# Gated retention layer followed by a differential attention layer, 1024 tokens

A Trainium2 kernel in Tile, and a series of changes to it. Each change is traced through the code, then its result is given.

The kernel runs two layers over 1024 tokens held as eight chunks of 128. Layer A walks 64 units (eight heads by eight chunks): TensorE forms the QKV and gate products, `rotate` applies the rotary tables, `score` and `combine` form the chunked retention with a running state `U`, and the gated result goes to `ogd`. Then `prep`, `gemm0`, `gemm1` and `fin1` apply the output projection, norm and residual, and the second layer runs differential attention by `scores`, `turn` and `values` before its own projection. Most products split each operand into a high and a low part and use three matmuls. Buffers come from tagged slot pools in SBUF and PSUM, and the framework derives all semaphores from the reads and writes of tiles.

## The inputs

The reference program's inputs, by name, type and shape:

~~~text
x: float32 [1, 1024, 1024]
pre_norm: float32 [2, 1024]
post_norm: float32 [2, 1024]
w_in_a: float32 [1, 1024, 6144]
w_out_a: float32 [1, 2048, 1024]
kv_norm: float32 [1024]
w_kv: float32 [1024, 2048]
w_in_b: float32 [1, 1024, 2048]
lam_q1: float32 [1, 64]
lam_k1: float32 [1, 64]
lam_q2: float32 [1, 64]
lam_k2: float32 [1, 64]
sub_norm_b: float32 [1, 128]
w_out_b: float32 [1, 1024, 1024]
~~~

## The kernel

This version passes the check below.

~~~python
import math
from contextlib import ExitStack
from itertools import islice
import numpy as np
import concourse.bass as bass
import concourse.tile as tile
from concourse import mybir
from concourse._compat import with_exitstack
from concourse.masks import make_identity
F32 = mybir.dt.float32
F32R = mybir.dt.float32r
AF = mybir.ActivationFunctionType
ALU = mybir.AluOpType
AX = mybir.AxisListType
P = 128
D = 1024
S = 1024
NC = S // P
NS = D // P
H = 8
DV = 256
EPS = 1e-6
LAM_INIT = 0.8 - 0.6 * math.exp(-0.3 * 1)
NEG = -3.0e38
def f32(ap):
    return ap.bitcast(F32)
@with_exitstack
def yoco_kernel(ctx: ExitStack, tc: tile.TileContext, a: dict):
    nc = tc.nc
    const = ctx.enter_context(tc.tile_pool(name="const", bufs=1))
    sb = ctx.enter_context(tc.tile_pool(name="sb", bufs=1))
    dram = ctx.enter_context(tc.tile_pool(name="dram", bufs=1, space=bass.MemoryType.DRAM))
    psum = ctx.enter_context(tc.tile_pool(name="psum", bufs=1, space=bass.MemoryType.PSUM))
    ogd = dram.tile([S, 2 * D], F32, name="ogd")
    y0d = dram.tile([S, D], F32, name="y0d")
    x2d = dram.tile([S, D], F32, name="x2d")
    og2d = dram.tile([S, D], F32, name="og2d")
    gd = dram.tile([S, D], F32, name="gd")
    uid = iter(range(1 << 30))
    BUFS = {"x": 4, "w": 12, "wa": 4, "st": 4, "k": 6, "v": 3, "m": 48, "u": 3}
    def sbuf(tag, shape, dt, nm):
        return sb.tile(shape, dt, name=f"{nm}_{next(uid)}", tag=tag, bufs=BUFS[tag])
    def xt(shape, nm, dt=F32R):
        return sbuf("x", shape, dt, nm)
    def wt(shape, nm, dt=F32R):
        return sbuf("w", shape, dt, nm)
    def wta(shape, nm, dt=F32R):
        return sbuf("wa", shape, dt, nm)
    def st_(shape, nm):
        return sbuf("st", shape, F32, nm)
    def kt(shape, nm, dt=F32):
        return sbuf("k", shape, dt, nm)
    def sm(n):
        return sbuf("m", [P, n], F32, "m")
    PB = {"g": 2, "s2": 2, "s": 2}
    def ps(tag, n=512):
        return psum.tile([P, n], F32, name=f"p{tag}_{next(uid)}", tag=tag, bufs=PB[tag])
    gains = const.tile([P, 25], F32, name="gains")
    g_pre0, g_pre1, g_kv, g_sub = gains[:, 0:8], gains[:, 8:16], gains[:, 16:24], gains[:, 24:25]
    ident = const.tile([P, P], F32, name="ident")
    mhalf = const.tile([P, 4], F32, name="mhalf")
    rstd = const.tile([P, NC], F32, name="rstd")
    def split(hi, lo, src, scale=None):
        if scale is None:
            nc.scalar.activation(hi, src, AF.Copy)
            nc.vector.tensor_tensor(out=lo, in0=src, in1=f32(hi), op=ALU.subtract)
        else:
            nc.scalar.activation(hi, src, AF.Copy, scale=scale)
            nc.vector.scalar_tensor_tensor(
                out=lo, in0=src, scalar=scale, in1=f32(hi), op0=ALU.mult, op1=ALU.subtract
            )
    def mm3(out, ops, first=True, last=True):
        n = 3 * len(ops)
        i = 0
        for lh, ll, rh, rl in ops:
            for l, r in ((lh, rh), (lh, rl), (ll, rh)):
                nc.tensor.matmul(out, l, r, start=(first and i == 0), stop=(last and i == n - 1))
                i += 1
    def rsqrt(out, in_, mul, add, n=1):
        t = sm(n)
        nc.vector.tensor_scalar(out=t, in0=in_, scalar1=mul, scalar2=add, op0=ALU.mult, op1=ALU.add)
        nc.gpsimd.tensor_tensor(out=out, in0=t, in1=mhalf[:, 0:n], op=ALU.pow)
    tabA = const.tile([P, 2 * S], F32, name="tabA", tag="tab")
    cosA = tabA[:, 0 : NC * 64].rearrange("p (c d) -> p c d", c=NC)
    ssinA = tabA[:, NC * 64 : NC * 192].rearrange("p (c e d) -> p c e d", c=NC, e=2)
    mask = tabA[:, 1536:1664]
    avec, svec, s2vec = (tabA[:, o : o + NC * H].rearrange("p (c h) -> p c h", c=NC) for o in (1664, 1728, 1792))
    dvs = tabA[:, 1856 : 1856 + 2 * H].rearrange("p (a h) -> p a h", a=2)
    xT = [[xt([P, NS, 512], f"xT{th}{hl}") for hl in range(2)] for th in range(2)]
    def load_x(c, parts=1):
        th, o = c // 4, (c % 4) * P
        n = NS // parts
        st = st_([P, NS, P], "stx")
        for i in range(parts):
            sl = slice(i * n, (i + 1) * n)
            nc.sync.dma_start(st[:, sl], a["xT"][c, :, sl])
            split(xT[th][0][:, sl, o : o + P], xT[th][1][:, sl, o : o + P], st[:, sl])
    def stats_x(c):
        xr = st_([P, D], "xr")
        nc.sync.dma_start(xr, a["x"][c * P : (c + 1) * P, :])
        junk = kt([P, D], "junk")
        ssq = sm(1)
        nc.scalar.activation(junk, xr, AF.Square, accum_out=ssq)
        r = rstd[:, c : c + 1]
        rsqrt(r, ssq, 1.0 / D, EPS)
        nc.vector.tensor_scalar(out=avec[:, c, :], in0=dvs[:, 0, :], scalar1=r, scalar2=r, op0=ALU.mult, op1=ALU.mult)
        nc.vector.tensor_scalar(out=svec[:, c, :], in0=dvs[:, 1, :], scalar1=r, scalar2=None, op0=ALU.mult)
        nc.vector.tensor_tensor(out=s2vec[:, c, :], in0=svec[:, c, :], in1=svec[:, c, :], op=ALU.mult)
    def load_qkv(h, s, tiles):
        w = wt([P, 2, 512], f"wq{h}{s}")
        tiles.append(w)
        st = st_([P, 512], "stw")
        nc.sync.dma_start(st, a["wa"][h, s, :, 0:512])
        split(w[:, 0, :], w[:, 1, :], st, g_pre0[:, s : s + 1])
    def load_gate(h, s, tiles):
        if s % 4 == 0:
            w = wta([P, 4, 2, 256], f"wg{h}{s}")
            tiles += [w[:, i] for i in range(4)]
        st = st_([P, 2, 256], "stg")
        nc.sync.dma_start(st, a["wa"][h, s : s + 2, :, 512:768].rearrange("s p c -> p s c"))
        for i in range(2):
            split(tiles[s + i][:, 0], tiles[s + i][:, 1], st[:, i], g_pre0[:, s + i : s + i + 1])
    def load_wa(h):
        wq, wg = [], []
        for s in range(NS):
            load_qkv(h, s, wq)
            if s % 2 == 1:
                load_gate(h, s - 1, wg)
        return wq, wg
    nc.sync.dma_start(gains, a["gains"])
    load_x(0, parts=2)
    wq, wg = [], []
    load_qkv(0, 0, wq)
    load_qkv(0, 1, wq)
    load_x(1)
    for s in range(2, NS):
        load_qkv(0, s, wq)
    make_identity(nc, ident)
    nc.vector.memset(mhalf, -0.5)
    nc.sync.dma_start(dvs, a["dvs"])
    nc.sync.dma_start(cosA, a["cosA"])
    nc.sync.dma_start(ssinA, a["ssinA"])
    stats_x(0)
    for s in range(0, NS, 2):
        load_gate(0, s, wg)
    nc.sync.dma_start(mask, a["mask"])
    load_x(2)
    stats_x(1)
    w_next = (wq, wg)
    def xs(c, s):
        th, o = c // 4, (c % 4) * P
        return xT[th][0][:, s, o : o + P], xT[th][1][:, s, o : o + P]
    def gemm_qkv(pqs, wq, slabs):
        for s in slabs:
            for c, pq in pqs:
                mm3(pq, [(*xs(c, s), wq[s][:, 0, :], wq[s][:, 1, :])], s == 0, s == NS - 1)
    def rotate(u):
        c = u["c"]
        pq, pp, wg = u["pq"], u["pp"], u["wg"]
        a1 = kt([P, 1024], "a1")
        r1, r2 = kt([P, 1024], "r1", F32R), kt([P, 768], "r2", F32R)
        t1, t2, qk, og = (a1[:, i * 256 : i * 256 + 256] for i in range(4))
        u.update(qk=qk, qkT=t1, sc=t2[:, 0:P], og=og)
        u["v"] = r1[:, 0:512].rearrange("p (a d) -> p a d", a=2)
        u["us"] = r1[:, 512:1024].rearrange("p (a d) -> p a d", a=2)
        u["kk"], u["qq"], u["ss"] = (r2[:, i * 256 : i * 256 + 256].rearrange("p (a d) -> p a d", a=2) for i in range(3))
        q4 = pq[:, 0:256].rearrange("p (f e d) -> p f e d", f=2, e=2)
        o4 = lambda t: t.rearrange("p (e f d) -> p f e d", e=2, f=2)
        cb = cosA[:, c, :].unsqueeze(1).unsqueeze(1).to_broadcast([P, 2, 2, 64])
        snb = ssinA[:, c].unsqueeze(2).to_broadcast([P, 2, 2, 64])
        nc.vector.tensor_tensor(out=o4(t1), in0=q4, in1=cb, op=ALU.mult)
        nc.vector.tensor_tensor(out=o4(t2), in0=q4[:, ::-1], in1=snb, op=ALU.mult)
        nc.gpsimd.tensor_tensor(out=qk, in0=t1, in1=t2, op=ALU.add)
        split(u["v"][:, 0, :], u["v"][:, 1, :], pq[:, 256:512], avec[:, c, u["h"] : u["h"] + 1])
    def gate_and_transpose(u):
        c, qk, qkT = u["c"], u["qk"], u["qkT"]
        pgt = u["pp"][:, 0:256]
        mm3(pgt, [(*xs(c, s), u["wg"][s][:, 0, :], u["wg"][s][:, 1, :]) for s in range(NS)])
        pt = ps("s", 256)
        nc.tensor.transpose(pt[:, 0:P], qk[:, 0:P], ident)
        nc.tensor.transpose(pt[:, P:256], qk[:, P:256], ident)
        nc.scalar.activation(qkT, pt, AF.Copy)
        nc.scalar.activation(u["og"], pgt, AF.Silu, scale=rstd[:, c : c + 1])
        if c < NC - 1:
            kk = u["kk"]
            nc.scalar.activation(kk[:, 0, :], qk[:, P:256], AF.Copy)
            nc.gpsimd.tensor_tensor(out=kk[:, 1, :], in0=qk[:, P:256], in1=f32(kk[:, 0, :]), op=ALU.subtract)
        if c > 0:
            qq = u["qq"]
            nc.scalar.activation(qq[:, 0, :], qkT[:, 0:P], AF.Copy)
            nc.gpsimd.tensor_tensor(out=qq[:, 1, :], in0=qkT[:, 0:P], in1=f32(qq[:, 0, :]), op=ALU.subtract)
    def score(u):
        qkT, sc, ss = u["qkT"], u["sc"], u["ss"]
        pS = ps("s", P)
        nc.tensor.matmul(pS, qkT[:, P:256], qkT[:, 0:P], start=True, stop=True)
        nc.vector.tensor_tensor(out=sc, in0=pS, in1=mask, op=ALU.mult)
        nc.scalar.activation(ss[:, 0, :], sc, AF.Copy)
        nc.vector.tensor_tensor(out=ss[:, 1, :], in0=sc, in1=f32(ss[:, 0, :]), op=ALU.subtract)
    state = {}
    def combine(u):
        h, c = u["h"], u["c"]
        v, us, kk, qq, ss, og = (u[x] for x in ("v", "us", "kk", "qq", "ss", "og"))
        g128 = (1.0 - 2.0 ** (-5.0 - h)) ** P
        pU, pk = u["pp"][:, 512:768], u["pp"][:, 768:1024]
        U = state.get("U")
        ops = [(ss[:, 0, :], ss[:, 1, :], v[:, 0, :], v[:, 1, :])]
        if c > 0:
            nc.scalar.activation(us[:, 0, :], U, AF.Copy, scale=g128)
            nc.vector.scalar_tensor_tensor(
                out=us[:, 1, :], in0=U, scalar=g128, in1=f32(us[:, 0, :]), op0=ALU.mult, op1=ALU.subtract
            )
            ops.append((qq[:, 0, :], qq[:, 1, :], us[:, 0, :], us[:, 1, :]))
        mm3(pU, ops)
        if c < NC - 1:
            mm3(pk, [(kk[:, 0, :], kk[:, 1, :], v[:, 0, :], v[:, 1, :])])
            Un = sbuf("u", [P, 256], F32, "U")
            if c == 0:
                nc.vector.tensor_copy(Un, pk)
            else:
                nc.vector.scalar_tensor_tensor(out=Un, in0=U, scalar=g128, in1=pk, op0=ALU.mult, op1=ALU.add)
            state["U"] = Un
        st6, mv, r = sm(6), sm(2), sm(1)
        nc.vector.bn_stats(st6, pU)
        nc.vector.bn_aggr(mv, st6)
        rsqrt(r, mv[:, 1:2], s2vec[:, c, h : h + 1], EPS)
        nc.vector.scalar_tensor_tensor(out=og, in0=pU, scalar=mv[:, 0:1], in1=og, op0=ALU.subtract, op1=ALU.mult)
        nc.vector.tensor_scalar(
            out=og, in0=og, scalar1=r, scalar2=svec[:, c, h : h + 1], op0=ALU.mult, op1=ALU.mult
        )
        nc.sync.dma_start(ogd[c * P : (c + 1) * P, h * DV : (h + 1) * DV], og)
    prev = None
    early = [ps("g"), ps("g")]
    gemm_qkv(list(enumerate(early)), w_next[0], range(NS))
    for i in range(H * NC):
        h, c = divmod(i, NC)
        if c == 0:
            wq, wg = w_next
        u = {"h": h, "c": c, "wg": wg, "pp": ps("s2", 1024)}
        u["pq"] = early[i] if i < 2 else ps("g")
        if i >= 2:
            gemm_qkv([(c, u["pq"])], wq, range(0, NS // 2))
        if prev:
            score(prev)
        if i >= 2:
            gemm_qkv([(c, u["pq"])], wq, range(NS // 2, NS))
        rotate(u)
        if prev:
            combine(prev)
        gate_and_transpose(u)
        prev = u
        if h == 0 and c + 2 < NC:
            if c + 3 < NC:
                load_x(c + 3)
            stats_x(c + 2)
        if c == (1 if h else 5) and h + 1 < H:
            w_next = load_wa(h + 1)
    score(prev)
    combine(prev)
    def load_wo(src, f, gain, hi, lo):
        st = st_([P, D], "sto")
        nc.sync.dma_start(st, src[f * P : (f + 1) * P, :])
        split(hi, lo, st, gain)
        return hi, lo
    def transposed(dst_h, dst_l, src):
        for q in range(2):
            pt = ps("s2", 512)
            for j in range(4):
                f = q * 4 + j
                nc.tensor.transpose(pt[:, j * P : (j + 1) * P], src[:, f * P : (f + 1) * P], ident)
            pv = pt.rearrange("p (j q) -> p j q", j=4)
            split(dst_h[:, q * 4 : q * 4 + 4, :], dst_l[:, q * 4 : q * 4 + 4, :], pv)
    def run(steps, lags):
        for i in range(NC + max(lags)):
            for f, lag in zip(steps, lags):
                if 0 <= i - lag < NC:
                    f(i - lag)
    gp0 = const.tile([P, D], F32, name="gp0", tag="gp")
    nc.sync.dma_start(gp0, a["post"][0:1, :].to_broadcast([P, D]))
    xw = [xt([P, 4, D], f"xw{hl}") for hl in range(2)]
    wo0 = [load_wo(a["woa"], f, None, xw[0][:, f, :], xw[1][:, f, :]) for f in range(4)]
    def wo_pair():
        w = wta([P, 2, D], "wo")
        return w[:, 0], w[:, 1]
    wo0 += [load_wo(a["woa"], f, None, *wo_pair()) for f in range(4, 8)]
    wo1 = []
    x2T = []
    T = {}
    def prep(grp, t):
        og = st_([P, D], "og")
        nc.sync.dma_start(og, ogd[t * P : (t + 1) * P, grp * D : (grp + 1) * D])
        oh, ol = kt([P, NS, P], "oh", F32R), kt([P, NS, P], "ol", F32R)
        transposed(oh, ol, og)
        T[t] = [og, oh, ol]
    def gemm0(t):
        og, oh, ol = T.pop(t)
        y = kt([P, D], "y")
        for hf in range(2):
            py = ps("g")
            cs = slice(hf * 512, hf * 512 + 512)
            mm3(py, [(oh[:, f, :], ol[:, f, :], wo0[f][0][:, cs], wo0[f][1][:, cs]) for f in range(8)])
            nc.scalar.activation(y[:, cs], py, AF.Copy)
        nc.sync.dma_start(y0d[t * P : (t + 1) * P, :], y)
        f = 8 + t
        wo1.append(load_wo(a["woa"], f, None, *((wt([P, D], "woh"), wt([P, D], "wol")) if t < 6 else wo_pair())))
    def gemm1(t):
        ts_ = slice(t * P, (t + 1) * P)
        og, oh, ol = T[t]
        y = kt([P, D], "y")
        nc.sync.dma_start(y, y0d[ts_, :])
        xr = st_([P, D], "xr")
        nc.sync.dma_start(xr, a["x"][ts_, :])
        for hf in range(2):
            py = ps("g")
            cs = slice(hf * 512, hf * 512 + 512)
            mm3(py, [(oh[:, f, :], ol[:, f, :], wo1[f][0][:, cs], wo1[f][1][:, cs]) for f in range(8)])
            nc.vector.tensor_tensor(out=y[:, cs], in0=py, in1=y[:, cs], op=ALU.add)
        ssq, r = sm(1), sm(1)
        nc.scalar.activation(og, y, AF.Square, accum_out=ssq)
        rsqrt(r, ssq, 1.0 / D, EPS)
        nc.vector.scalar_tensor_tensor(out=y, in0=y, scalar=r, in1=gp0, op0=ALU.mult, op1=ALU.mult)
        nc.vector.tensor_tensor(out=xr, in0=y, in1=xr, op=ALU.add)
        nc.sync.dma_start(x2d[ts_, :], xr)
        ssq2, r2 = sm(1), sm(1)
        nc.scalar.activation(og, xr, AF.Square, accum_out=ssq2)
        rsqrt(r2, ssq2, 1.0 / D, EPS)
        nc.scalar.activation(y, xr, AF.Copy, scale=r2)
        T[t] = y
    def fin1(t):
        th, o = t // 4, (t % 4) * P
        if t % 4 == 0:
            x2T.append([xt([P, NS, 512], f"x2T{th}{hl}") for hl in range(2)])
        transposed(x2T[th][0][:, :, o : o + P], x2T[th][1][:, :, o : o + P], T.pop(t))
    run([lambda t: prep(0, t), gemm0], [0, 1])
    tabB = const.tile([P, 2 * S], F32, name="tabB", tag="tab")
    rot = tabB[:, 1024:1792].rearrange("p (a d) -> p a d", a=3)
    cosB = tabB[:, 0 : NC * 32].rearrange("p (c d) -> p c d", c=NC)
    ssinB = tabB[:, NC * 32 : NC * 96].rearrange("p (c e d) -> p c e d", c=NC, e=2)
    nc.sync.dma_start(cosB, a["cosB"])
    nc.sync.dma_start(ssinB, a["ssinB"])
    gp1 = const.tile([P, D], F32, name="gp1", tag="gp")
    nc.sync.dma_start(gp1, a["post"][1:2, :].to_broadcast([P, D]))
    nlam = const.tile([P, 1], F32, name="nlam")
    gsub = const.tile([P, 1], F32, name="gsub")
    gq = const.tile([P, NS], F32, name="gq")
    nc.vector.tensor_scalar(out=gq, in0=g_pre1, scalar1=0.125, scalar2=None, op0=ALU.mult)
    def lambdas():
        lam = st_([P, 256], "lam")
        nc.sync.dma_start(lam, a["lam"].to_broadcast([P, 256]))
        le = sm(2)
        lp = st_([P, 2, 64], "lp")
        lv = lam.rearrange("p (a b d) -> p a b d", a=2, b=2)
        nc.vector.tensor_tensor(out=lp, in0=lv[:, :, 0, :], in1=lv[:, :, 1, :], op=ALU.mult)
        nc.vector.tensor_reduce(out=le, in_=lp, axis=AX.X, op=ALU.add)
        nc.scalar.activation(le, le, AF.Exp)
        nc.vector.tensor_tensor(out=nlam, in0=le[:, 1:2], in1=le[:, 0:1], op=ALU.subtract)
        nc.vector.tensor_scalar(out=nlam, in0=nlam, scalar1=-LAM_INIT, scalar2=None, op0=ALU.add)
        nc.vector.tensor_scalar(out=gsub, in0=g_sub, scalar1=1.0 - LAM_INIT, scalar2=None, op0=ALU.mult)
    def load_gate_b(half, s, w):
        st = st_([P, 512], "stb")
        nc.sync.dma_start(st, a["wbg"][half, s])
        split(w[:, 0, :], w[:, 1, :], st, g_pre1[:, s : s + 1])
        return w
    def load_head(h, s):
        st = st_([P, 384], "stb")
        nc.sync.dma_start(st, a["wbh"][h, s])
        w = wt([P, 2, 384], f"wbh{h}{s}")
        split(w[:, 0, 0:P], w[:, 1, 0:P], st[:, 0:P], gq[:, s : s + 1])
        split(w[:, 0, P:], w[:, 1, P:], st[:, P:], g_kv[:, s : s + 1])
        return w
    def x2s(c, s):
        th, o = c // 4, (c % 4) * P
        return x2T[th][0][:, s, o : o + P], x2T[th][1][:, s, o : o + P]
    def gemm_piece(pq, w, c, s):
        mm3(pq, [(*x2s(c, s), w[s][:, 0, :], w[s][:, 1, :])], s == 0, s == NS - 1)
    w_next = []
    def slab(w, s):
        if w == 1:
            w_next.append(load_gate_b(1, s, wt([P, 2, 512], f"wbg1{s}")))
        elif w < 2 + H:
            w_next.append(load_head(w - 2, s))
    def ahead(w, c, s):
        if s == 0 and 1 <= c <= 4:
            slab(w, c - 1)
        if c == NC - 1 and s < 4:
            slab(w, 4 + s)
    def gate_unit(half, c):
        pq = ps("g")
        for s in range(NS):
            gemm_piece(pq, w_cur, c, s)
            ahead(half + 1, c, s)
        vg = kt([P, 512], "vg")
        nc.scalar.activation(vg, pq, AF.Silu)
        nc.sync.dma_start(gd[c * P : (c + 1) * P, half * 512 : half * 512 + 512], vg)
    for i in range(NC + 1):
        if i < NC:
            prep(1, i)
        if i > 0:
            gemm1(i - 1)
        if i > 1:
            fin1(i - 2)
        if i in (3, 5):
            wg2 = wta([P, 2, 2, 512], "wbg")
            w_next += [load_gate_b(0, i - 3 + k, wg2[:, k]) for k in range(2)]
    w_next += [load_gate_b(0, s, wt([P, 2, 512], f"wbg0{s}")) for s in range(4, NS)]
    w_cur, w_next = w_next, []
    gate_unit(0, 0)
    fin1(NC - 1)
    for u in range(1, 2 * NC):
        if u == NC:
            w_cur, w_next = w_next, []
        gate_unit(u // NC, u % NC)
    lambdas()
    groups = {}
    def group(h, c):
        key = (h, c // 4)
        if key not in groups:
            qk = wta([P, 2, 2, 512], f"qk{h}{c}")
            v = sbuf("v", [P, 4, P], F32, f"v{h}{c}")
            groups[key] = qk, v
        return groups[key]
    def rotate_b(h, c, pq):
        qk, v = group(h, c)
        r = rot
        x4 = pq[:, 0:256].rearrange("p (x e d) -> p x e d", x=4, e=2)
        o4 = lambda t: t.rearrange("p (x e d) -> p x e d", x=4, e=2)
        cb = cosB[:, c, :].unsqueeze(1).unsqueeze(1).to_broadcast([P, 4, 2, 32])
        snb = ssinB[:, c].unsqueeze(1).to_broadcast([P, 4, 2, 32])
        nc.vector.tensor_tensor(out=o4(r[:, 0]), in0=x4, in1=cb, op=ALU.mult)
        nc.vector.tensor_tensor(out=o4(r[:, 1]), in0=x4[:, :, ::-1], in1=snb, op=ALU.mult)
        nc.gpsimd.tensor_tensor(out=r[:, 2], in0=r[:, 0], in1=r[:, 1], op=ALU.add)
        nc.scalar.activation(v[:, c % 4], pq[:, 256:384], AF.Copy)
        return h, c, r
    def transpose_b(h, c, r):
        qk, v = group(h, c)
        o = (c % 4) * P
        pt = ps("s", 256)
        for i in range(2):
            nc.tensor.transpose(pt[:, i * P : (i + 1) * P], r[:, 2, i * P : (i + 1) * P], ident)
        pv = pt.rearrange("p (x k) -> p x k", x=2)
        split(qk[:, :, 0, o : o + P], qk[:, :, 1, o : o + P], pv)
    def scores(u):
        h, b, nk = u["h"], u["b"], u["nk"]
        q, qs = groups[h, b // 4][0][:, 0], slice(b % 4 * P, b % 4 * P + P)
        sc = [ps("s2", 1024) for t in range(2)]
        for c0 in range(0, nk, 512):
            n = min(512, nk - c0)
            k = groups[h, c0 // 512][0][:, 1]
            for i, (ql, kl) in enumerate(((0, 0), (0, 1), (1, 0))):
                for t in range(2):
                    rows = slice(t * 64, t * 64 + 64)
                    nc.tensor.matmul(
                        sc[t][:, c0 : c0 + n], q[rows, ql, qs], k[rows, kl, 0:n], start=(i == 0), stop=(i == 2)
                    )
        nm, s_ = sm(2), sm(2)
        pr = [kt([P, D], f"pr{t}") for t in range(2)]
        for t in range(2):
            nc.vector.memset(sc[t][0:64, nk - 64 : nk], NEG)
            nc.vector.tensor_reduce(out=nm[:, t : t + 1], in_=sc[t][:, :nk], axis=AX.X, op=ALU.max, negate=True)
            nc.scalar.activation(pr[t][:, :nk], sc[t][:, :nk], AF.Exp, bias=nm[:, t : t + 1], accum_out=s_[:, t : t + 1])
        rc, cf = sm(2), sm(1)
        nc.vector.reciprocal(rc, s_)
        nc.vector.tensor_scalar(out=cf, in0=s_[:, 0:1], scalar1=rc[:, 1:2], scalar2=nlam, op0=ALU.mult, op1=ALU.mult)
        w = pr[0][:, :nk]
        nc.vector.scalar_tensor_tensor(out=w, in0=pr[1][:, :nk], scalar=cf, in1=w, op0=ALU.mult, op1=ALU.add)
        u.update(w=w, rc=rc)
    def turn(u, i):
        w = u["w"]
        if i == 0:
            u["wT"] = kt([P, D], "wT")
        k0, k1 = i * 512, min(u["nk"], i * 512 + 512)
        if k0 >= k1:
            return
        pt = ps("s")
        for k in range(k0, k1, P):
            nc.tensor.transpose(pt[:, k - k0 : k - k0 + P], w[:, k : k + P], ident)
        nc.scalar.activation(u["wT"][:, k0:k1], pt[:, : k1 - k0], AF.Copy)
    valued = set()
    def values(u):
        h, b, wT, rc = u["h"], u["b"], u["wT"], u["rc"]
        valued.add((h, b))
        po = ps("s", P)
        for kb in range(b + 1):
            v = groups[h, kb // 4][1]
            nc.tensor.matmul(po, wT[:, kb * P : (kb + 1) * P], v[:, kb % 4], start=(kb == 0), stop=(kb == b))
        o = sbuf("u", [P, 2, P], F32, "o")
        sq, r = sm(1), sm(1)
        nc.scalar.activation(o[:, 0], po, AF.Copy, scale=rc[:, 0:1])
        nc.scalar.activation(o[:, 1], o[:, 0], AF.Square, accum_out=sq)
        rsqrt(r, sq, 1.0 / P, EPS)
        nc.gpsimd.tensor_tensor(out=o[:, 1], in0=o[:, 0], in1=r.to_broadcast([P, P]), op=ALU.mult)
        nc.sync.dma_start(og2d[b * P : (b + 1) * P, h * P : (h + 1) * P], o[:, 1])
    def attend(blocks):
        blocks = [{"h": h, "b": b, "nk": (b + 1) * P} for h, b in blocks]
        a_, b_ = None, None
        for u in blocks + [None, None]:
            pieces = []
            if u:
                pieces.append(lambda: scores(u))
            if a_:
                pieces.append(lambda: values(a_))
            if b_:
                pieces.append(lambda: turn(b_, 0))
                if b_["nk"] > 512:
                    pieces.append(lambda: turn(b_, 1))
            yield pieces
            a_, b_ = b_, u
    wob = {}
    def load_wob(f, hi, lo):
        wob[f] = load_wo(a["wob"], f, gsub, hi, lo)
    def out_prep(t):
        assert (H - 1, t) in valued
        ts_ = slice(t * P, (t + 1) * P)
        og, g = st_([P, D], "og"), st_([P, D], "g")
        nc.sync.dma_start(og, og2d[ts_, :])
        nc.sync.dma_start(g, gd[ts_, :])
        nc.vector.tensor_tensor(out=og, in0=og, in1=g, op=ALU.mult)
        oh, ol = (w.rearrange("p (f q) -> p f q", f=NS) for w in wo_pair())
        for q in range(2):
            pt = ps("s")
            for j in range(4):
                f = q * 4 + j
                nc.tensor.transpose(pt[:, j * P : (j + 1) * P], og[:, f * P : (f + 1) * P], ident)
            pv = pt.rearrange("p (j q) -> p j q", j=4)
            split(oh[:, q * 4 : q * 4 + 4, :], ol[:, q * 4 : q * 4 + 4, :], pv)
        T[t] = oh, ol
    def out_gemm(t):
        ts_ = slice(t * P, (t + 1) * P)
        oh, ol = T.pop(t)
        y = kt([P, D], "y")
        xr = st_([P, D], "xr")
        nc.sync.dma_start(xr, x2d[ts_, :])
        sq2, sq, r = sm(2), sm(1), sm(1)
        junk = spare
        for hf in range(2):
            cs = slice(hf * 512, hf * 512 + 512)
            py = ps("g")
            for f in range(8):
                mm3(py, [(oh[:, f, :], ol[:, f, :], wob[f][0][:, cs], wob[f][1][:, cs])], f == 0, f == 7)
                yield
            nc.scalar.activation(junk, py, AF.Square, accum_out=sq2[:, hf : hf + 1])
            nc.vector.tensor_tensor(out=y[:, cs], in0=py, in1=gp1[:, cs], op=ALU.mult)
        nc.vector.tensor_tensor(out=sq, in0=sq2[:, 0:1], in1=sq2[:, 1:2], op=ALU.add)
        rsqrt(r, sq, 1.0 / D, EPS)
        for hf in range(2):
            cs = slice(hf * 512, hf * 512 + 512)
            nc.vector.scalar_tensor_tensor(out=y[:, cs], in0=y[:, cs], scalar=r, in1=xr[:, cs], op0=ALU.mult, op1=ALU.add)
            nc.sync.dma_start(a["out"][ts_, cs], y[:, cs])
    def outs():
        for t in range(NC):
            if t + 1 < NC:
                out_prep(t + 1)
            yield from out_gemm(t)
    LAG = 2
    att = attend([(h, b) for h in range(H) for b in range(NC)])
    prev = None
    for i in range(H * NC):
        h, c = divmod(i, NC)
        if c == 0:
            w_cur, w_next = w_next, []
        pieces = next(att) if i >= LAG else []
        pq = ps("g", 384)
        for s in range(NS):
            gemm_piece(pq, w_cur, c, s)
            ahead(h + 3, c, s)
            if s == 4 and prev:
                transpose_b(*prev)
            if s % 2 == 1 and s // 2 < len(pieces):
                pieces[s // 2]()
        prev = rotate_b(h, c, pq)
        if h == H - 1:
            if c == 4:
                xw = [xt([P, 4, D], f"wob{hl}") for hl in range(2)]
            if 1 <= c <= 2:
                load_wob(c + 3, wt([P, D], "wobh"), wt([P, D], "wobl"))
            elif c >= 4:
                load_wob(c - 4, xw[0][:, c - 4], xw[1][:, c - 4])
    transpose_b(*prev)
    for f in range(6, 8):
        load_wob(f, wt([P, D], "wobh"), wt([P, D], "wobl"))
    spare = xt([P, 512], "spare", F32)
    out_prep(0)
    og_ = outs()
    for step in att:
        for p in step:
            p()
            for _ in range(3):
                next(og_, None)
    for _ in og_:
        pass
def _constants():
    f = np.float32
    tok = np.arange(S, dtype=f)
    def table(half):
        inv = np.power(f(10000.0), -np.arange(half, dtype=f) / f(half))
        ang = tok[:, None] * inv[None, :]
        return np.cos(ang), np.sin(ang)
    c, s = table(64)
    cosA = np.ascontiguousarray(c.reshape(NC, P, 64).transpose(1, 0, 2))
    s = s.reshape(NC, P, 64).transpose(1, 0, 2)
    ssinA = np.ascontiguousarray(np.stack([-s, s], axis=2))
    c, s = table(32)
    cosB = np.ascontiguousarray(c.reshape(NC, P, 32).transpose(1, 0, 2))
    s = s.reshape(NC, P, 32).transpose(1, 0, 2)
    ssinB = np.ascontiguousarray(np.stack([-s, s], axis=2))
    lg = np.log1p(-np.exp2(-5.0 - np.arange(H)))
    pos = np.arange(P)[:, None] + 1.0
    dvs = np.stack([np.exp(-pos * lg[None, :]) * P**-0.5, np.exp(pos * lg[None, :])], axis=1)
    mask = (np.arange(P)[None, :] >= np.arange(P)[:, None]).astype(f)
    return {
        "cosA": cosA.astype(f),
        "ssinA": ssinA.astype(f),
        "cosB": cosB.astype(f),
        "ssinB": ssinB.astype(f),
        "dvs": np.ascontiguousarray(dvs).astype(f),
        "mask": mask,
    }
def _layout(i):
    x = np.asarray(i["x"])[0]
    xT = x.reshape(NC, P, NS, P).transpose(0, 3, 2, 1)
    w = np.asarray(i["w_in_a"])[0]
    q = w[:, 0:1024].reshape(D, H, 2, 64)
    k = w[:, 1024:2048].reshape(D, H, 2, 64)
    qk = np.stack([q, k], axis=3)
    v = w[:, 2048:4096].reshape(D, H, DV)
    g = w[:, 4096:6144].reshape(D, H, DV)
    wa = np.concatenate([qk.reshape(D, H, 256), v, g], axis=2)
    wa = wa.reshape(NS, P, H, 768).transpose(2, 0, 1, 3)
    wi = np.asarray(i["w_in_b"])[0]
    wkv = np.asarray(i["w_kv"])
    wbg = wi[:, 1024:].reshape(NS, P, 2, 512).transpose(2, 0, 1, 3)
    cols = [wi[:, :1024], wkv[:, :1024], wkv[:, 1024:]]
    wbh = np.stack([m.reshape(NS, P, H, P) for m in cols], axis=3).transpose(2, 0, 1, 3, 4).reshape(H, NS, P, 384)
    pre = np.asarray(i["pre_norm"])
    cols = [pre[0].reshape(NS, P).T, pre[1].reshape(NS, P).T, np.asarray(i["kv_norm"]).reshape(NS, P).T]
    cols.append(np.asarray(i["sub_norm_b"]).reshape(P, 1))
    lam = [np.asarray(i[k]).reshape(1, 64) for k in ("lam_q1", "lam_k1", "lam_q2", "lam_k2")]
    return {
        "x": x,
        "xT": xT,
        "wa": wa,
        "woa": np.asarray(i["w_out_a"])[0],
        "wbg": wbg,
        "wbh": wbh,
        "wob": np.asarray(i["w_out_b"])[0],
        "gains": np.concatenate(cols, axis=1),
        "post": np.asarray(i["post_norm"]),
        "lam": np.concatenate(lam, axis=1),
    }
def kernel(**inputs):
    import concourse.bacc as bacc
    from concourse.bass_utils import run_bass_kernel_spmd
    host = {**_layout(inputs), **_constants()}
    nc = bacc.Bacc("TRN2", target_bir_lowering=False, num_devices=1)
    arrays, aps = {}, {}
    for name, v in host.items():
        v = np.ascontiguousarray(v)
        arrays[f"in_{name}"] = v
        aps[name] = nc.dram_tensor(f"in_{name}", v.shape, mybir.dt.from_np(v.dtype), kind="ExternalInput").ap()
    aps["out"] = nc.dram_tensor("out_0", (S, D), F32, kind="ExternalOutput").ap()
    with tile.TileContext(nc) as tc:
        yoco_kernel(tc, aps)
    r = run_bass_kernel_spmd(nc, [arrays], core_ids=[0])
    return np.asarray(r.results[0]["out_0"]).reshape(1, S, D)
~~~

## The check

Each version is built for the chip and then run in the instruction-level simulator with its race detector on. The run must end, and the outputs must be finite and agree with the reference within bounds. A version can fail by a data race (a PSUM bank conflict among them), a semaphore race, a deadlock, NaN or inf, wrong values, a read of memory that it has not written, or a refusal by the build. The simulator fills memory that was never written with NaN and refuses most reads of bytes that still belong to an earlier tile. Tile gives a tile its slot at its first write; tiles of one tag take their slots in the order in which the code first writes them, while other ready work may be reordered; a deadlock over slots is found when the kernel is built.

## Change 1, to the kernel above

~~~diff
--- before.py
+++ after.py
@@ -87,14 +87,12 @@
     avec, svec, s2vec = (tabA[:, o : o + NC * H].rearrange("p (c h) -> p c h", c=NC) for o in (1664, 1728, 1792))
     dvs = tabA[:, 1856 : 1856 + 2 * H].rearrange("p (a h) -> p a h", a=2)
     xT = [[xt([P, NS, 512], f"xT{th}{hl}") for hl in range(2)] for th in range(2)]
-    def load_x(c, parts=1):
+    E = 3
+    def load_x(c):
         th, o = c // 4, (c % 4) * P
-        n = NS // parts
         st = st_([P, NS, P], "stx")
-        for i in range(parts):
-            sl = slice(i * n, (i + 1) * n)
-            nc.sync.dma_start(st[:, sl], a["xT"][c, :, sl])
-            split(xT[th][0][:, sl, o : o + P], xT[th][1][:, sl, o : o + P], st[:, sl])
+        nc.sync.dma_start(st, a["xT"][c])
+        split(xT[th][0][:, :, o : o + P], xT[th][1][:, :, o : o + P], st)
     def stats_x(c):
         xr = st_([P, D], "xr")
         nc.sync.dma_start(xr, a["x"][c * P : (c + 1) * P, :])
@@ -127,25 +125,31 @@
             if s % 2 == 1:
                 load_gate(h, s - 1, wg)
         return wq, wg
-    nc.sync.dma_start(gains, a["gains"])
-    load_x(0, parts=2)
     wq, wg = [], []
-    load_qkv(0, 0, wq)
-    load_qkv(0, 1, wq)
-    load_x(1)
-    for s in range(2, NS):
-        load_qkv(0, s, wq)
+    for s in range(NS):
+        st = st_([P, D], "st0")
+        xe, w0 = st[:, 0 : E * P], st[:, 512:1024]
+        nc.sync.dma_start(xe, a["xE"][s])
+        nc.sync.dma_start(w0, a["wa"][0, s, :, 0:512])
+        if s == 0:
+            nc.sync.dma_start(gains, a["gains"])
+        split(xT[0][0][:, s, 0 : E * P], xT[0][1][:, s, 0 : E * P], xe)
+        w = wt([P, 2, 512], f"wq0{s}")
+        split(w[:, 0, :], w[:, 1, :], w0, g_pre0[:, s : s + 1])
+        wq.append(w)
+        if s == 4:
+            nc.sync.dma_start(dvs, a["dvs"])
+            nc.sync.dma_start(cosA, a["cosA"])
+            nc.sync.dma_start(ssinA, a["ssinA"])
     make_identity(nc, ident)
     nc.vector.memset(mhalf, -0.5)
-    nc.sync.dma_start(dvs, a["dvs"])
-    nc.sync.dma_start(cosA, a["cosA"])
-    nc.sync.dma_start(ssinA, a["ssinA"])
     stats_x(0)
     for s in range(0, NS, 2):
         load_gate(0, s, wg)
     nc.sync.dma_start(mask, a["mask"])
-    load_x(2)
     stats_x(1)
+    load_x(E)
+    stats_x(2)
     w_next = (wq, wg)
     def xs(c, s):
         th, o = c // 4, (c % 4) * P
@@ -172,10 +176,14 @@
         nc.vector.tensor_tensor(out=o4(t2), in0=q4[:, ::-1], in1=snb, op=ALU.mult)
         nc.gpsimd.tensor_tensor(out=qk, in0=t1, in1=t2, op=ALU.add)
         split(u["v"][:, 0, :], u["v"][:, 1, :], pq[:, 256:512], avec[:, c, u["h"] : u["h"] + 1])
-    def gate_and_transpose(u):
-        c, qk, qkT = u["c"], u["qk"], u["qkT"]
-        pgt = u["pp"][:, 0:256]
-        mm3(pgt, [(*xs(c, s), u["wg"][s][:, 0, :], u["wg"][s][:, 1, :]) for s in range(NS)])
+    def gate(u, s0, s1):
+        c, pgt = u["c"], u["pp"][:, 0:256]
+        for s in range(s0, s1):
+            mm3(pgt, [(*xs(c, s), u["wg"][s][:, 0, :], u["wg"][s][:, 1, :])], s == 0, s == NS - 1)
+        if s1 == NS:
+            u["pgt"] = pgt
+    def transpose_qk(u):
+        c, qk, qkT, pgt = u["c"], u["qk"], u["qkT"], u["pgt"]
         pt = ps("s", 256)
         nc.tensor.transpose(pt[:, 0:P], qk[:, 0:P], ident)
         nc.tensor.transpose(pt[:, P:256], qk[:, P:256], ident)
@@ -229,26 +237,40 @@
         )
         nc.sync.dma_start(ogd[c * P : (c + 1) * P, h * DV : (h + 1) * DV], og)
     prev = None
-    early = [ps("g"), ps("g")]
+    early = [ps("g"), ps("g"), ps("s")]
     gemm_qkv(list(enumerate(early)), w_next[0], range(NS))
     for i in range(H * NC):
         h, c = divmod(i, NC)
         if c == 0:
             wq, wg = w_next
         u = {"h": h, "c": c, "wg": wg, "pp": ps("s2", 1024)}
-        u["pq"] = early[i] if i < 2 else ps("g")
-        if i >= 2:
-            gemm_qkv([(c, u["pq"])], wq, range(0, NS // 2))
-        if prev:
+        if i < E:
+            u["pq"] = early[i]
+            if i < 2:
+                rotate(u)
+            gate(u, 0, 3)
+            if prev:
+                score(prev)
+            gate(u, 3, NS)
+            if prev:
+                combine(prev)
+            if i >= 2:
+                rotate(u)
+        else:
+            u["pq"] = ps("g")
+            gemm_qkv([(c, u["pq"])], wq, range(0, 2))
+            if i == E:
+                transpose_qk(prev)
+            gemm_qkv([(c, u["pq"])], wq, range(2, NS // 2))
             score(prev)
-        if i >= 2:
             gemm_qkv([(c, u["pq"])], wq, range(NS // 2, NS))
-        rotate(u)
-        if prev:
+            rotate(u)
             combine(prev)
-        gate_and_transpose(u)
+            gate(u, 0, NS)
+        if i != E - 1:
+            transpose_qk(u)
         prev = u
-        if h == 0 and c + 2 < NC:
+        if h == 0 and 1 <= c < NC - 2:
             if c + 3 < NC:
                 load_x(c + 3)
             stats_x(c + 2)
@@ -637,6 +659,7 @@
     return {
         "x": x,
         "xT": xT,
+        "xE": xT[:3].transpose(2, 1, 0, 3).reshape(NS, P, 3 * P),
         "wa": wa,
         "woa": np.asarray(i["w_out_a"])[0],
         "wbg": wbg,
~~~

The change loads the first three chunks from `xE`, computes three early QKV products, the third under tag `s`, and splits `gate_and_transpose` into `gate` and `transpose_qk`. Two things are to be checked: whether the two `s` slots serve `early[2]` until its `rotate` alongside the `pt` and `pS` tiles, and whether each unit's `rotate` and `transpose_qk` precede its `score` and `combine`.

`gemm_qkv` first writes `early[2]` before the loop, so it holds one `s` slot from there. The other slot then takes, in order, `pt` and `pS` of unit 0, then `pt` and `pS` of unit 1. Each `pt` is emptied by `nc.scalar.activation(qkT, pt, AF.Copy)` and each `pS` by the multiplication with `mask`; neither needs `early[2]`. In iteration 2 `rotate(u)` reads `early[2]` for the last time and frees its slot, before `pt` of unit 2 is written in iteration 3. One slot is enough until then.

Units 0 and 1 call `rotate(u)` and `transpose_qk(u)` in their own iteration and meet `score(prev)` and `combine(prev)` in the next. Unit 2 is rotated in iteration 2, and `if i == E:` calls `transpose_qk(prev)` ahead of `score(prev)` in iteration 3. Later units make both calls before `prev = u`. Each `gate` that reaches `NS` sets `u["pgt"]` ahead of `transpose_qk`.

`xE` fills chunks 0 to 2, `load_x(E)` fills 3, and the loop loads 4 to 7.

Verdict: it passes the check.

Result: the version passed the check.

## Change 2, to the kernel above

~~~diff
--- before.py
+++ after.py
@@ -201,7 +201,8 @@
         h, c = u["h"], u["c"]
         v, us, kk, qq, ss, og = (u[x] for x in ("v", "us", "kk", "qq", "ss", "og"))
         g128 = (1.0 - 2.0 ** (-5.0 - h)) ** P
-        pU, pk = u["pp"][:, 512:768], u["pp"][:, 768:1024]
+        pp = ps("s2")
+        pU, pk = pp[:, 0:256], pp[:, 256:512]
         U = state.get("U")
         ops = [(ss[:, 0, :], ss[:, 1, :], v[:, 0, :], v[:, 1, :])]
         if c > 0:
~~~

In `combine`, `pU` and `pk` become halves of a new 512-column `s2` tile instead of columns 512 to 1024 of `u["pp"]`. Two things are to be checked: whether the two `s2` slots can serve the new tile and each unit's `u["pp"]` in order of first write, and whether starting the `pk` group leaves the `pU` result intact in the bank they share.

Each `u["pp"]` is first written by the gate product in `gate_and_transpose(u)` and last read there by the `Silu` activation, since `combine` no longer names it. The new `pp` is first written by `mm3(pU, ops)` and last read in the same `combine`. First writes alternate: gate of unit 0, `combine` of unit 0 in iteration 1, gate of unit 1, `combine` of unit 1. For every tile, the one two first writes back has all its readers earlier in the code, so two slots serve the sequence without a circle.

`ps("s2")` has 512 fp32 columns, which is 2 KiB, one bank. The three or six matmuls of `pU` stand before `mm3(pk` in the code, the framework keeps matmuls into one bank of a tile in the order of the code, and the Trainium skill (TensorE: Matmul & The Clock Gate) states that matmuls complete in program order. Its PSUM page states that the first matmul of a group clears the written bits of the bank and leaves the data. No matmul adds to `pU` afterwards, so `bn_stats(st6, pU)` reads the finished sum.

Verdict: it passes the check.

Result: the version passed the check.

## Change 3, on top of change 1

~~~diff
--- before.py
+++ after.py
@@ -147,9 +147,8 @@
     for s in range(0, NS, 2):
         load_gate(0, s, wg)
     nc.sync.dma_start(mask, a["mask"])
+    load_x(2)
     stats_x(1)
-    load_x(E)
-    stats_x(2)
     w_next = (wq, wg)
     def xs(c, s):
         th, o = c // 4, (c % 4) * P
~~~

Before the main loop, `load_x(2)` is now called ahead of `stats_x(1)`, and the calls `load_x(E)` and `stats_x(2)` are removed. Two things are to be checked: whether every chunk of `xT` that `xs` returns is written before a matmul reads it, and whether the `rstd`, `avec`, `svec` and `s2vec` entries of every chunk are written before they are used.

Chunk 3 lies in columns 384 to 511 of `xT[0]`. The preamble fills columns 0 to 383 from `xE`, and `load_x(2)` writes 256 to 383 a second time. In the loop `load_x(c + 3)` is reached for `c` 1 to 4, which gives chunks 4 to 7. No line writes columns 384 to 511. In iteration 3, `gemm_qkv([(c, u["pq"])], wq, range(0, 2))` begins with the high part at slab 0, `xT[0][0][:, 0, 384:512]`, bytes that nothing has filled.

`stats_x` runs for chunks 0, 1 and 3 to 7, so chunk 2 has no entries either, and `rotate` of unit 2 scales by `avec[:, 2, 0:1]`. In the code that `rotate` follows `combine` of unit 1. Its VectorE work stands there behind the update of `U` and `bn_stats`, which wait for that unit's `mm3(pk`. On TensorE the chunk 3 product comes next in the code after that `mm3`, and its `g` slot was freed by `rotate` of unit 0. If the work keeps the order of the code, the unwritten `xT` columns are likely to be read first; either read alone is enough for the failure.

Verdict: it reads memory that it has not written, or goes out of bounds.

Result: the version read memory that it had not written, or went out of bounds.

~~~text
RuntimeError: Attempt to read data for sbuf tensor xT00_0_76 (id: 11) accessed memory that's uninitialized
~~~
